# A change to a kernel

A Trainium2 kernel in Tile. Each change is traced through the code before it is run; then its result is given, and at the end why.

## The inputs

From the reference program:

~~~python
D_MODEL = 1024
BATCH = 1
SEQ = 512
DEPTH = 1
CHUNK = 64
Q_BLOCK = 128
D_FF = 2816
FFN_RES_WEIGHT = 0.5
ADA_SUBLAYERS = 3
ADA_WIDTH = ADA_SUBLAYERS * 3 * D_MODEL
MLA_HEADS = 8
MLA_Q_RANK = 256
MLA_KV_RANK = 128
MLA_NOPE = 64
MLA_ROPE = 32
MLA_V = 64
ROPE_THETA = 10000.0
CA_HEADS = 8
CA_HEAD_DIM = 64
CA_LEFT_CHUNKS = 8
CA_BAND = CA_LEFT_CHUNKS + 1
MAX_REL_DIST = 256
CA_WIDTH = CA_HEADS * CA_HEAD_DIM
MLA_OUT_WIDTH = MLA_HEADS * MLA_V
W_IN_COLS = MLA_Q_RANK + MLA_KV_RANK + MLA_ROPE + 3 * CA_WIDTH + 2 * D_MODEL
EPS = 1e-6
NEG_INF = -1e30
kernel_name = "hybrid_mla_chunkattn_macaron_adaln"
_drawn_inputs = setup_inputs
def setup_inputs(seed: int = 0) -> dict:
    key = jax.random.key(seed)
    ks = jax.random.split(key, 24)
    L, D = DEPTH, D_MODEL
    def w(k, shape, fan_in, mult=1.0):
        return jax.random.normal(k, shape, jnp.float32) * (mult * fan_in ** -0.5)
    def gain(k, shape):
        return 1.0 + 0.1 * jax.random.normal(k, shape, jnp.float32)
    offsets = jax.random.randint(ks[2], (BATCH, 1), 0, 64, dtype=jnp.int32) * CHUNK
    positions = offsets + jnp.arange(SEQ, dtype=jnp.int32)[None, :]
    return {
        "x": jax.random.normal(ks[0], (BATCH, SEQ, D), jnp.float32),
        "c": jax.random.normal(ks[1], (BATCH, D), jnp.float32),
        "positions": positions,
        "w_ada": w(ks[3], (L, D, ADA_WIDTH), D),
        "b_ada": 0.1 * jax.random.normal(ks[4], (L, ADA_WIDTH), jnp.float32),
        "ffn1_norm": gain(ks[5], (L, D)),
        "ffn1_w_in": w(ks[6], (L, D, 2 * D_FF), D),
        "ffn1_w_out": w(ks[7], (L, D_FF, D), D_FF),
        "mix_norm": gain(ks[8], (L, D)),
        "w_in": w(ks[9], (L, D, W_IN_COLS), D),
        "mla_q_norm": gain(ks[10], (L, MLA_Q_RANK)),
        "mla_w_uq": w(ks[11], (L, MLA_Q_RANK, MLA_HEADS * (MLA_NOPE + MLA_ROPE)), MLA_Q_RANK),
        "mla_kv_norm": gain(ks[12], (L, MLA_KV_RANK)),
        "mla_w_ukv": w(ks[13], (L, MLA_KV_RANK, MLA_HEADS * (MLA_NOPE + MLA_V)), MLA_KV_RANK),
        "rel_bias": 0.5 * jax.random.normal(ks[14], (L, 2 * MAX_REL_DIST + 1, CA_HEADS), jnp.float32),
        "w_branch_a": w(ks[15], (L, MLA_OUT_WIDTH, D), MLA_OUT_WIDTH),
        "w_branch_b": w(ks[16], (L, CA_WIDTH, D), CA_WIDTH),
        "w_out": w(ks[17], (L, D, D), D),
        "ffn2_norm": gain(ks[18], (L, D)),
        "ffn2_w_in": w(ks[19], (L, D, 2 * D_FF), D),
        "ffn2_w_out": w(ks[20], (L, D_FF, D), D_FF),
        "final_norm": gain(ks[21], (D,)),
    }
def setup_inputs(seed=0):
    import zlib
    import numpy as np
    out = dict(_drawn_inputs(seed))
    spreads = {}
    factors = {'mix_norm': 2.803, 'mla_q_norm': 8.0, 'mla_kv_norm': 3.27}
    for name, (base, spread) in spreads.items():
        noise = np.random.default_rng([zlib.crc32(name.encode()), seed]).standard_normal(out[name].shape)
        drawn = base * np.exp(spread * noise) if base else spread * noise
        out[name] = __import__('jax').numpy.asarray(drawn.astype(out[name].dtype))
    for name, factor in factors.items():
        out[name] = (out[name] * factor).astype(out[name].dtype)
    return out
~~~

## The kernel

This version passes the check below.

~~~python
import math
from contextlib import ExitStack
import numpy as np
import concourse.bass as bass
import concourse.tile as tile
from concourse import mybir
from concourse.masks import make_identity
F32 = mybir.dt.float32
F32R = mybir.dt.float32r
I32 = mybir.dt.int32
AF = mybir.ActivationFunctionType
ALU = mybir.AluOpType
AX = mybir.AxisListType
PSUM = bass.MemoryType.PSUM
P = 128
S = 512
D = 1024
NT = S // P
KT = D // P
FF = 2816
NF = FF // P
F0 = 3
HEADS = 8
NOPE, ROPE = 64, 32
QD = NOPE + ROPE
HROPE = ROPE // 2
LAT = 256 + 128 + 32
EPS = 1e-6
BIG = 1e30
MLA_SCALE = QD ** -0.5
CA_SCALE = 64 ** -0.5
COL_FFN1, COL_MIX, COL_FFN2, COL_Q, COL_KV, COL_C = 0, 8, 16, 24, 26, 27
COL_B = 35
EARLY = 2
NCOL = COL_B + 72
def split_bits(value, bits, parts):
    out = []
    for _ in range(parts - 1):
        _, e = math.frexp(value)
        q = 2.0 ** (e - bits)
        piece = math.floor(value / q) * q
        out.append(piece)
        value -= piece
    out.append(float(np.float32(value)))
    return out
class Head:
    def __init__(self, blk, h, scores, mask, v, out):
        self.blk, self.nc, self.h, self.scores_into, self.mask, self.out = blk, blk.nc, h, scores, mask, out
        self.probs = blk.sc4((P, 10 * P))
        self.st = blk.stat()
        self.v = v
        self.offs = [P * (qi * (qi + 1) // 2) for qi in range(NT)]
        self.pts = {}
    def scores(self, qi):
        nc = self.nc
        n, o = (qi + 1) * P, self.offs[qi]
        s = self.blk.bank("s")
        self.scores_into(s, qi, n)
        p = self.probs[:, o:o + n]
        low, tot, inv = (self.st[:, 4 * qi + i:4 * qi + i + 1] for i in range(3))
        nc.vector.tensor_tensor_reduce(
            p, s[:, :n], self.mask[:, (NT - 1 - qi) * P:], 1.0, 3.0e38, ALU.add, ALU.min, low)
        nc.scalar.activation(p, p, AF.Exp, scale=-1.0, bias=low, accum_out=tot)
        nc.vector.reciprocal(inv, tot)
        nc.vector.tensor_scalar(p, p, inv, None, op0=ALU.mult)
    def turn(self, kb):
        nc = self.nc
        n = (NT - kb) * P
        pt = self.blk.bank("t")
        for i, qi in enumerate(range(kb, NT)):
            o = self.offs[qi] + kb * P
            nc.tensor.transpose(pt[:, i * P:(i + 1) * P], self.probs[:, o:o + P], self.blk.ident)
        pair = self.blk.slot([P, 2, 512], F32R, "pt")
        ph, pl = pair[:, 0], pair[:, 1]
        nc.scalar.copy(ph[:, :n], pt[:, :n])
        nc.vector.tensor_tensor(pl[:, :n], pt[:, :n], ph[:, :n].bitcast(F32), op=ALU.subtract)
        self.pts[kb] = ph, pl
    def values(self, kb):
        mm = self.nc.tensor.matmul
        if kb == 0:
            self.vs = self.blk.v_parts(self.v, self.h)
            self.o = self.blk.bank("o")
        n = (NT - kb) * P
        for i, part in enumerate(self.pts[kb]):
            mm(self.o[:, kb * P:], self.vs[:, kb], part[:, :n], start=kb == 0 and i == 0, stop=kb == NT - 1 and i == 1)
    def finish(self):
        nc, blk, h = self.nc, self.blk, self.h
        o32, b = blk.o32[:, h // 2 % 2], (h % 2) * 64
        main, rest = slice(b, b + 64), slice(64 - b, 128 - b)
        nc.scalar.copy(o32[main], self.o[rest])
        nc.vector.tensor_tensor(o32[main], self.o[main], o32[main], op=ALU.add)
        if h % 2:
            self.out.append(blk.slot([P, 2, S], F32R, "o_hl"))
            blk.split(o32, self.out[-1][:, 0], self.out[-1][:, 1])
class Fill:
    def __init__(self, ahead):
        self.jobs, self.ready, self.run, self.ahead = [], [], None, ahead
    def add(self, prepare, run):
        self.jobs.append((prepare, run))
    def look(self, n):
        while self.jobs and len(self.ready) < n:
            prepare, run = self.jobs.pop(0)
            self.ready.append((run, prepare()))
    def __call__(self, n):
        while n > 0:
            if self.run is None:
                self.look(1)
                if not self.ready:
                    return
                run, units = self.ready.pop(0)
                self.run = run(units)
                self.look(self.ahead)
            try:
                next(self.run)
                n -= 1
            except StopIteration:
                self.run = None
    def drain(self):
        self(1 << 30)
class Block:
    def __init__(self, tc, io, ctx):
        self.tc, self.nc, self.io = tc, tc.nc, io
        nc = self.nc
        self.fix = ctx.enter_context(tc.tile_pool(name="fix", bufs=1))
        self.ring = ctx.enter_context(tc.tile_pool(name="ring", bufs=3))
        self.main = ctx.enter_context(tc.tile_pool(name="main", bufs=NF))
        self.ps = ctx.enter_context(tc.tile_pool(name="ps", bufs=2, space=PSUM))
        fix = self.fix
        self.x = fix.tile([P, NT, D], F32, tag="x16", name="x_sb")
        dram = ctx.enter_context(tc.tile_pool(name="dram", bufs=1, space=bass.MemoryType.DRAM))
        self.x_home = [dram.tile([P, D], F32, name=f"x_home{t}") for t in range(NT)]
        self.hH = fix.tile([P, KT, S], F32R, name="h_hi")
        self.hL = fix.tile([P, KT, S], F32R, name="h_lo")
        self.ident = fix.tile([P, P], F32, name="ident")
        self.ones = fix.tile([P, P], F32R, name="ones")
        self.cols = fix.tile([P, NCOL], F32, name="cols_sb")
        self.cact = fix.tile([P, KT], F32, name="cact")
        self.neghalf = fix.tile([P, 4], F32, name="neghalf")
        self.scale = [fix.tile([P, KT], F32, name=f"scale{i}") for i in range(3)]
        self.shift = [fix.tile([P, KT], F32, name=f"shift{i}") for i in range(3)]
        self.cos = fix.tile([P, NT, HROPE], F32, name="cos_sb")
        self.sin = fix.tile([P, NT, HROPE], F32, name="sin_sb")
        self.ss = fix.tile([P, NT, 2], F32, name="ss")
        self.rstd = fix.tile([P, NT], F32, name="rstd")
        make_identity(nc, self.ident)
        nc.gpsimd.memset(self.ones.bitcast(F32), 1.0)
        nc.gpsimd.memset(self.neghalf, -0.5)
    def bank(self, tag):
        return self.ps.tile([P, 512], F32, tag=tag, name="ps_" + tag, bufs={"mm": 3, "o": 1}.get(tag, 2))
    def slot(self, shape, dtype, name):
        return self.main.tile(list(shape), dtype, tag="slot", name=name, bufs=NF)
    def sc4(self, shape=(P, D), dtype=F32):
        return self.ring.tile(list(shape), dtype, tag="sc4", name="sc4")
    def raw(self, n, src):
        t = self.ring.tile([P, n], F32, tag="raw", name="raw", bufs=4)
        self.nc.sync.dma_start(t, src)
        return t
    def split(self, src, hi, lo, low_engine=None):
        nc = self.nc
        nc.scalar.copy(hi, src)
        (low_engine or nc.vector).tensor_tensor(lo, src, hi.bitcast(F32), op=ALU.subtract)
    def unit(self, n, src, low_engine=None, store=None):
        raw = self.raw(n, src)
        if store:
            hi, lo = (store([P, n], F32R, "w" + p) for p in "hl")
        else:
            hi = self.ring.tile([P, n], F32R, tag="wh", name="wh")
            lo = self.ring.tile([P, n], F32R, tag="wl", name="wl")
        self.split(raw, hi, lo, low_engine or self.low_engine)
        return hi, lo
    def mm3(self, ps, lhs, rhs, start, stop):
        (lh, ll), (rh, rl) = lhs, rhs
        mm = self.nc.tensor.matmul
        mm(ps, lh, rh, start=start, stop=False)
        mm(ps, lh, rl, start=False, stop=False)
        mm(ps, ll, rh, start=False, stop=stop)
    def rsqrt(self, out, mean):
        nc = self.nc
        n = mean.shape[-1]
        nc.gpsimd.tensor_tensor(out, mean, self.neghalf[:, :n], op=ALU.pow)
    def square_half(self, t, hf, junk):
        self.nc.scalar.activation(
            junk, self.x[:, t, hf * 512:(hf + 1) * 512], AF.Square,
            scale=1.0 / 32.0, accum_out=self.ss[:, t, hf:hf + 1])
    def token_rstd(self, t):
        nc = self.nc
        nc.vector.tensor_scalar(self.ss[:, t, 0:1], self.ss[:, t, 0:1], EPS, None, op0=ALU.add)
        nc.vector.tensor_tensor(self.ss[:, t, 0:1], self.ss[:, t, 0:1], self.ss[:, t, 1:2], op=ALU.add)
        self.rsqrt(self.rstd[:, t:t + 1], self.ss[:, t, 0:1])
    def norm_token(self, t, which, xn):
        nc = self.nc
        nc.vector.tensor_scalar(xn, self.x[:, t], self.rstd[:, t:t + 1], None, op0=ALU.mult)
        h32 = xn.rearrange("p (k c) -> p k c", k=KT)
        for g in range(2):
            pt = self.bank("t")
            for j in range(4):
                nc.tensor.transpose(pt[:, j * P:(j + 1) * P], xn[:, (4 * g + j) * P:(4 * g + j + 1) * P], self.ident)
            for j in range(4):
                k = 4 * g + j
                sc, sh = self.scale[which][:, k:k + 1], self.shift[which][:, k:k + 1]
                if j == 0:
                    nc.vector.tensor_scalar(h32[:, k], pt[:, j * P:(j + 1) * P], sc, sh, op0=ALU.mult, op1=ALU.add)
                else:
                    nc.scalar.activation(h32[:, k], pt[:, j * P:(j + 1) * P], AF.Identity, scale=sc, bias=sh)
        ts = slice(t * P, (t + 1) * P)
        self.split(h32, self.hH[:, :, ts], self.hL[:, :, ts])
    def ada_step(self, acc, j, w, first=False):
        if first:
            self.nc.vector.tensor_scalar(acc, w, self.cact[:, j:j + 1], None, op0=ALU.mult)
        else:
            self.nc.vector.scalar_tensor_tensor(acc, w, self.cact[:, j:j + 1], acc, op0=ALU.mult, op1=ALU.add)
    def ada_columns(self, acc, vec):
        nc = self.nc
        res = self.ring.tile([P, KT], F32, tag="adac", name="adac", bufs=2)
        for g in range(0, KT, 4):
            pt = self.bank("t")
            for j in range(4):
                nc.tensor.transpose(pt[:, j * P:(j + 1) * P], acc[:, (g + j) * P:(g + j + 1) * P], self.ident)
            nc.vector.tensor_reduce(res[:, g:g + 4], pt.rearrange("p (j c) -> p j c", j=4), axis=AX.X, op=ALU.add)
        b = COL_B + KT * vec
        nc.vector.tensor_tensor(res, res, self.cols[:, b:b + KT], op=ALU.add)
        return res
    def ada_rows(self, acc, out):
        nc = self.nc
        hi, lo = self.sc4(dtype=F32R), self.sc4(dtype=F32R)
        self.split(acc, hi, lo)
        for hf in range(2):
            cs = slice(hf * 512, (hf + 1) * 512)
            ps = self.bank("t")
            nc.tensor.matmul(ps, self.ones, hi[:, cs], start=True, stop=False)
            nc.tensor.matmul(ps, self.ones, lo[:, cs], start=False, stop=True)
            nc.scalar.mul(out[:, cs], ps, 0.5)
    def ada_vector(self, vec):
        io, nc = self.io, self.nc
        layer, kind = divmod(vec, 3)
        acc = self.main.tile([P, D], F32, tag="ada", name="ada_acc", bufs=1)
        if kind == 2:
            nc.gpsimd.memset(acc, 0.0)
            nc.scalar.dma_start(acc[0:1], io["b_ada"][:, vec * D:(vec + 1) * D])
        for j in range(KT):
            self.ada_step(acc, j, self.raw(D, io["w_ada"][j * P:(j + 1) * P, vec * D:(vec + 1) * D]), j == 0 and kind < 2)
            yield
        if kind == 2:
            self.gate[layer] = self.fix.tile([P, D], F32, tag="gate", name="gate_bc", bufs=2)
            self.ada_rows(acc, self.gate[layer])
        else:
            res = self.ada_columns(acc, vec)
            if kind == 0:
                nc.vector.tensor_copy(self.shift[layer], res)
            else:
                col = (COL_FFN1, COL_MIX, COL_FFN2)[layer]
                nc.vector.scalar_tensor_tensor(
                    self.scale[layer], res, 1.0, self.cols[:, col:col + KT], op0=ALU.add, op1=ALU.mult)
        yield
    def vectors(self, vecs):
        for vec in vecs:
            yield from self.ada_vector(vec)
    @staticmethod
    def advance(gen, n):
        for _ in range(n):
            next(gen, None)
    def rope_angles(self):
        nc, io = self.nc, self.io
        n = NT * HROPE
        work = self.sc4((P, 4, n))
        pos_i = self.ring.tile([P, NT], I32, tag="posi", name="pos_i", bufs=1)
        freq, pos = work[:, 3, :HROPE], work[:, 3, HROPE:HROPE + NT]
        nc.scalar.dma_start(pos_i, io["pos"])
        nc.scalar.dma_start(freq, io["freq"])
        nc.vector.tensor_copy(pos, pos_i)
        ang, q, r = (work[:, i] for i in range(3))
        for t in range(NT):
            nc.vector.tensor_scalar(ang[:, t * HROPE:(t + 1) * HROPE], freq, pos[:, t:t + 1], None, op0=ALU.mult)
        magic = 1.5 * 2.0 ** 23
        nc.vector.tensor_scalar(q, ang, 1.0 / (2.0 * math.pi), magic, op0=ALU.mult, op1=ALU.add)
        nc.vector.tensor_scalar(q, q, magic, None, op0=ALU.subtract)
        big = magic * 2.0 ** 11
        nc.vector.tensor_scalar(r, q, big, big, op0=ALU.add, op1=ALU.subtract)
        nc.vector.tensor_tensor(q, q, r, op=ALU.subtract)
        for piece in split_bits(2.0 * math.pi, 12, 4):
            for part in (r, q):
                nc.vector.scalar_tensor_tensor(ang, part, -piece, ang, op0=ALU.mult, op1=ALU.add)
        lim = 3.1415925
        nc.vector.tensor_scalar(ang, ang, lim, -lim, op0=ALU.min, op1=ALU.max)
        sin = self.sin.rearrange("p t f -> p (t f)")
        cos = self.cos.rearrange("p t f -> p (t f)")
        nc.scalar.activation(sin, ang, AF.Sin)
        nc.scalar.activation(q, ang, AF.Sin, scale=0.5)
        nc.vector.tensor_tensor(q, q, q, op=ALU.mult)
        nc.vector.tensor_scalar(cos, q, -2.0, 1.0, op0=ALU.mult, op1=ALU.add)
    def start(self):
        nc, io = self.nc, self.io
        nc.scalar.dma_start(self.cols, io["cols"])
        for t in range(NT):
            nc.sync.dma_start(self.x[:, t], io["x"][t * P:(t + 1) * P])
        nc.scalar.activation(self.cact, self.cols[:, COL_C:COL_C + KT], AF.Silu)
        gain, bsc = self.cols[:, COL_FFN1:COL_FFN1 + KT], self.cols[:, COL_B + KT:COL_B + 2 * KT]
        base = self.ring.tile([P, KT], F32, tag="adac", name="base", bufs=2)
        nc.vector.scalar_tensor_tensor(base, bsc, 1.0, gain, op0=ALU.add, op1=ALU.mult)
        xns = []
        for t in range(NT):
            xn = self.slot([P, D], F32, "xn0")
            nc.scalar.activation(xn, self.x[:, t], AF.Square, scale=1.0 / 32.0, accum_out=self.ss[:, t, 0:1])
            nc.vector.tensor_scalar(self.ss[:, t, 1:2], self.ss[:, t, 0:1], EPS, None, op0=ALU.add)
            self.rsqrt(self.rstd[:, t:t + 1], self.ss[:, t, 1:2])
            nc.vector.tensor_scalar(xn, self.x[:, t], self.rstd[:, t:t + 1], None, op0=ALU.mult)
            xns.append(xn)
        with self.tc.manual_schedule(engines={mybir.EngineType.PE, mybir.EngineType.SP, mybir.EngineType.DVE}):
            return self.first_units(xns, gain, base)
    def first_units(self, xns, gain, base):
        nc, io = self.nc, self.io
        ones = self.ones.bitcast(F32)[:, 0:1]
        banks = [self.bank(tag) for tag in ("mm", "mm", "mm", "o", "s", "s")]
        turned = [self.slot([P, 2, S], F32, "xn_t") for _ in range(KT // 2)]
        def turn(k):
            pt = self.bank("t")
            for t in range(NT):
                nc.tensor.transpose(pt[:, t * P:(t + 1) * P], xns[t][:, k * P:(k + 1) * P], self.ident)
            nc.scalar.copy(turned[k // 2][:, k % 2], pt)
        accs, units = {}, {}
        def load(k):
            parts = []
            for g in range(2):
                parts.append(self.slot([P, D], F32, "w_first"))
                nc.sync.dma_start(parts[-1], io["w_first"][k, g])
            units[k] = self.unit(2 * F0 * P, io["w1_first"][k], low_engine=nc.gpsimd)
            accs[k] = self.slot([P, 2 * P], F32, "ada0"), parts
        def steps(k, js):
            if k < KT:
                acc, parts = accs[k]
                for j in js:
                    self.ada_step(acc, j, parts[j // 4][:, j % 4 * 2 * P:(j % 4 + 1) * 2 * P], j == 0)
        def modulate(k, between):
            acc, _ = accs.pop(k)
            pa = self.bank("t")
            for i in range(2):
                nc.tensor.matmul(pa[:, i:i + 1], acc[:, i * P:(i + 1) * P], ones, start=True, stop=True)
            sh, sc = self.shift[0][:, k:k + 1], self.scale[0][:, k:k + 1]
            nc.vector.tensor_scalar(sh, pa[:, 0:1], self.cols[:, COL_B + k:COL_B + k + 1], None, op0=ALU.add)
            nc.vector.tensor_scalar(sc, pa[:, 1:2], gain[:, k:k + 1], base[:, k:k + 1], op0=ALU.mult, op1=ALU.add)
            h32 = self.sc4((P, S))
            nc.scalar.activation(h32, turned[k // 2][:, k % 2], AF.Identity, scale=sc, bias=sh)
            between()
            self.split(h32, self.hH[:, k], self.hL[:, k])
        def mms(k, unit, group):
            hi, lo = unit
            for i in group:
                cs = slice(i * P, (i + 1) * P)
                self.mm3(banks[i], (hi[:, cs], lo[:, cs]), (self.hH[:, k], self.hL[:, k]), k == 0, k == KT - 1)
        turn(0)
        load(0)
        load(1)
        load(2)
        steps(0, range(KT))
        modulate(0, lambda: steps(1, range(4)))
        for k in range(1, KT):
            turn(k)
        for j in range(4):
            steps(1, (j + 4,))
            steps(2, (j,))
        for k in range(KT):
            if k + 3 < KT:
                load(k + 3)
            pairs = [((k + 2, j + 4), (k + 3, j)) for j in range(4)]
            def ahead(js):
                for j in js:
                    for kk, jj in pairs[j]:
                        steps(kk, (jj,))
            mms(k, units[k], range(EARLY))
            if k < KT - 1:
                modulate(k + 1, lambda: ahead(range(2)))
                ahead(range(2, 4))
            mms(k, units[k], range(EARLY, 2 * F0))
        return banks
    def swiglu(self, psg, psu):
        nc = self.nc
        sc = self.sc4((P, 2, S))
        nc.scalar.activation(sc[:, 0], psg, AF.Silu)
        nc.vector.tensor_tensor(sc[:, 1], sc[:, 0], psu, op=ALU.mult)
        act = self.slot([P, 2, S], F32R, "act")
        self.split(sc[:, 1], act[:, 0], act[:, 1])
        return act
    def ffn_up(self, w1, fs, side, early=0):
        jobs = [(f, gu) for f in fs for gu in range(2)]
        ps, units, acts = {}, {}, []
        def mms(job, ns):
            hi, lo = units[job]
            for k in range(KT):
                cs = slice(k * P, (k + 1) * P)
                self.mm3(ps[job][:, ns], (hi[:, cs], lo[:, cs]), (self.hH[:, k, ns], self.hL[:, k, ns]),
                         k == 0, k == KT - 1)
        for i, job in enumerate(jobs):
            f, gu = job
            units[job] = self.unit(D, w1[f, gu])
            ps[job] = self.bank("o" if f % 2 and gu else "mm")
            if i < early:
                mms(job, slice(0, S // 2))
                if i < early - 1:
                    continue
                for late in jobs[:early]:
                    mms(late, slice(S // 2, S))
            else:
                mms(job, slice(0, S))
            while len(acts) < len(fs) and (fs[len(acts)], 1) in ps:
                n = fs[len(acts)]
                acts.append(self.swiglu(ps[n, 0], ps[n, 1]))
                side(n)
        return acts
    def down(self, lhs, nk, w2, gate, tail, after, store=None):
        nc = self.nc
        nu = nk // 2
        def mms(u, unit, t, ps):
            hi, lo = unit
            for j in range(2):
                k = 2 * u + j
                cs = slice(j * 512, (j + 1) * 512)
                self.mm3(ps[t], lhs(k, t), (hi[:, cs], lo[:, cs]), k == 0, k == nk - 1)
        for hf in range(2):
            cs = slice(hf * 512, (hf + 1) * 512)
            ps = [self.bank(tag) for tag in (("mm", "mm", "mm", "o") if hf else ("s", "s", "t", "t"))]
            held = []
            for u in range(nu):
                unit = self.unit(D, w2[hf][:, 2 * u:2 * u + 2], store=store if hf else None)
                if u < nu - (tail if hf else 1):
                    for t in range(NT):
                        mms(u, unit, t, ps)
                else:
                    held.append((u, unit))
            for t in range(NT):
                for u, unit in held:
                    mms(u, unit, t, ps)
                y32 = self.sc4()
                y = y32[:, cs]
                nc.vector.tensor_tensor(y, ps[t], gate[:, cs], op=ALU.mult)
                nc.vector.tensor_tensor(self.x[:, t, cs], self.x[:, t, cs], y, op=ALU.add)
                self.square_half(t, hf, y)
                if hf:
                    self.token_rstd(t)
                    after(t, y32)
    def v_parts(self, v, h):
        nc = self.nc
        vs = self.vs[:, h % 2]
        o = (h % 2) * 64
        for i in range(2):
            src, dst = v[i][:, :, h * 64:(h + 1) * 64], vs[:, 2 * i:2 * i + 2]
            hi, lo = dst[:, :, o:o + 64], dst[:, :, 64 - o:128 - o]
            nc.scalar.copy(hi, src)
            nc.gpsimd.tensor_tensor(lo, src, hi.bitcast(F32), op=ALU.subtract)
        return vs
    def projection(self, src, evacuate):
        def run(unit):
            hi, lo = unit
            ps = self.bank("mm")
            for k in range(KT):
                cs = slice(k * P, (k + 1) * P)
                self.mm3(ps, (hi[:, cs], lo[:, cs]), (self.hH[:, k], self.hL[:, k]), k == 0, k == KT - 1)
                if k == KT - 1:
                    evacuate(ps)
                yield
        self.fill.add(lambda: self.unit(D, src), run)
    def branch(self, o, src, evacuate):
        def run(unit, m0):
            hi, lo = unit
            for m in (m0, m0 + 1):
                ps = self.bank("mm")
                for k in range(4):
                    cs = slice((m - m0) * 512 + k * P, (m - m0) * 512 + (k + 1) * P)
                    self.mm3(ps, (hi[:, cs], lo[:, cs]), (o[k][:, 0], o[k][:, 1]), k == 0, k == 3)
                    if k == 3:
                        evacuate(m, ps)
                    yield
        return [(lambda m0=m0: self.unit(D, src[:, m0:m0 + 2]), lambda unit, m0=m0: run(unit, m0)) for m0 in range(0, KT, 2)]
    def stat(self):
        return self.main.tile([P, 16], F32, tag="stat", name="stat", bufs=4)
    def latents(self, t, wlat, lat_q, lat_kv, kpe):
        nc = self.nc
        ts = slice(t * P, (t + 1) * P)
        ps = self.bank("s")
        for k in range(KT):
            hi, lo = wlat[k // 2]
            cs = slice(k % 2 * LAT, (k % 2 + 1) * LAT)
            self.mm3(ps[:, :LAT], (self.hH[:, k, ts], self.hL[:, k, ts]), (hi[:, cs], lo[:, cs]), k == 0, k == KT - 1)
        st = self.stat()
        lat = self.sc4((P, 2, 384))
        nc.scalar.activation(lat[:, 0, :256], ps[:, :256], AF.Square, scale=1.0 / 16.0, accum_out=st[:, 0:1])
        nc.scalar.activation(lat[:, 0, 256:], ps[:, 256:384], AF.Square, accum_out=st[:, 1:2])
        nc.vector.tensor_scalar(st[:, 1:2], st[:, 1:2], 1.0 / 128.0, None, op0=ALU.mult)
        nc.vector.tensor_scalar(st[:, 0:2], st[:, 0:2], EPS, None, op0=ALU.add)
        self.rsqrt(st[:, 2:4], st[:, 0:2])
        nc.vector.tensor_scalar(lat[:, 0, :256], ps[:, :256], st[:, 2:3], None, op0=ALU.mult)
        nc.vector.tensor_scalar(lat[:, 0, 256:], ps[:, 256:384], st[:, 3:4], None, op0=ALU.mult)
        nc.scalar.copy(kpe[:, t], ps[:, 384:LAT])
        yield
        pt = self.bank("mm")
        for j in range(3):
            js = slice(j * P, (j + 1) * P)
            nc.tensor.transpose(pt[:, js], lat[:, 0, js], self.ident)
        for j in range(3):
            js = slice(j * P, (j + 1) * P)
            nc.scalar.mul(lat[:, 1, js], pt[:, js], self.cols[:, COL_Q + j:COL_Q + j + 1])
        both = lat[:, 1, :256].rearrange("p (j c) -> p j c", j=2)
        self.split(both, lat_q[0][:, :, ts], lat_q[1][:, :, ts])
        self.split(lat[:, 1, 256:], lat_kv[:, 0, ts], lat_kv[:, 1, ts])
    def rotate(self, v, cos, sin, shape):
        x1, x2 = v
        a, b, c, d = (self.rot[:, i, :math.prod(shape)] for i in range(4))
        if len(shape) > 1:
            a, b, c, d = (z.rearrange("p (h f) -> p h f", h=shape[0]) for z in (a, b, c, d))
        tt = self.nc.vector.tensor_tensor
        tt(a, x1, cos, op=ALU.mult)
        tt(b, x2, sin, op=ALU.mult)
        tt(c, x1, sin, op=ALU.mult)
        tt(d, x2, cos, op=ALU.mult)
        tt(x1, a, b, op=ALU.subtract)
        tt(x2, c, d, op=ALU.add)
    def mla_inputs(self, kpe):
        nc, io, fill = self.nc, self.io, self.fill
        wlat = []
        for u in range(4):
            raw = self.raw(2 * LAT, io["w_lat"][:, 2 * u:2 * u + 2])
            wlat.append([self.slot([P, 2 * LAT], F32R, "wlat") for _ in range(2)])
            self.split(raw, *wlat[-1])
        lat_q = [self.slot([P, 2, S], F32R, "lat_q") for _ in range(2)]
        lat_kv = self.slot([P, 2, S], F32R, "lat_kv")
        self.rot = self.main.tile([P, 4, HEADS * HROPE], F32, tag="ada", name="rot", bufs=1)
        groups = ((0, 512), (512, 256))
        wq_tiles = [self.slot([P, 2, 512], F32R, "wq") for _ in range(3)]
        wq = [[(wq_tiles[k], slice(0, 512)), (wq_tiles[2], slice(k * 256, (k + 1) * 256))] for k in range(2)]
        wkv = [self.slot([P, 2, 512], F32R, "wkv") for _ in range(2)]
        for k in range(2):
            raw = self.raw(768, io["w_uq"][:, k])
            for (tile_, cs), (o, n) in zip(wq[k], groups):
                self.split(raw[:, o:o + n], tile_[:, 0, cs], tile_[:, 1, cs])
        raw = self.raw(D, io["w_ukv"])
        for g in range(2):
            self.split(raw[:, g * 512:(g + 1) * 512], wkv[g][:, 0], wkv[g][:, 1])
        q_tok, k_tok, v_a = [], [], []
        def queries(t):
            ts = slice(t * P, (t + 1) * P)
            q_tok.append(self.slot([P, HEADS * QD], F32, "q_tok"))
            q = q_tok[t]
            for g, (o, n) in enumerate(groups):
                ps = self.bank("mm")
                for k in range(2):
                    tile_, cs = wq[k][g]
                    self.mm3(ps[:, :n], (lat_q[0][:, k, ts], lat_q[1][:, k, ts]), (tile_[:, 0, cs], tile_[:, 1, cs]),
                             k == 0, k == 1)
                nc.scalar.mul(q[:, o:o + n], ps[:, :n], -MLA_SCALE)
            v = q.rearrange("p (h d) -> p h d", h=HEADS)
            cos = self.cos[:, t].unsqueeze(1).to_broadcast([P, HEADS, HROPE])
            sin = self.sin[:, t].unsqueeze(1).to_broadcast([P, HEADS, HROPE])
            self.rotate((v[:, :, NOPE:NOPE + HROPE], v[:, :, NOPE + HROPE:]), cos, sin, [HEADS, HROPE])
        def keys_values(t):
            ts = slice(t * P, (t + 1) * P)
            for g, (dst, name) in enumerate(((k_tok, "k_tok"), (v_a, "v_a"))):
                if t % 2 == 0:
                    dst.append(self.slot([P, 2, 512], F32, name))
                ps = self.bank("mm")
                self.mm3(ps, (lat_kv[:, 0, ts], lat_kv[:, 1, ts]), (wkv[g][:, 0], wkv[g][:, 1]), True, True)
                nc.scalar.copy(dst[t // 2][:, t % 2], ps)
        parts = []
        for t in range(NT):
            nc.scalar.dma_start(self.x_home[t], self.x[:, t])
            parts.append(self.latents(t, wlat, lat_q, lat_kv, kpe))
        first = lambda t: next(parts[t])
        def second(t):
            next(parts[t], None)
            self.rotate((kpe[:, t, :HROPE], kpe[:, t, HROPE:]), self.cos[:, t], self.sin[:, t], [HROPE])
        first(0)
        first(1)
        second(0)
        first(2)
        second(1)
        queries(0)
        keys_values(0)
        first(3)
        second(2)
        queries(1)
        keys_values(1)
        fill(2)
        second(3)
        queries(2)
        keys_values(2)
        fill(2)
        queries(3)
        keys_values(3)
        fill(3)
        return q_tok, k_tok, v_a
    def ca_pair(self, pr):
        nc, io = self.nc, self.io
        pair = []
        def evacuate(kind, ps):
            if not kind:
                pair.append([self.slot([P, 2, S], F32R, "ca_q")])
            else:
                pair[0] += [self.slot([P, 2, S], F32R, "ca_k") for _ in range(2)]
            for i in range(2):
                m, o = slice(i * 64, i * 64 + 64), slice(64 - i * 64, 128 - i * 64)
                if kind == 0:
                    q = pair[0][0][:, i]
                    nc.scalar.mul(q[m], ps[m], -CA_SCALE)
                    nc.vector.scalar_tensor_tensor(
                        q[o], ps[m], -CA_SCALE, q[m].bitcast(F32), op0=ALU.mult, op1=ALU.subtract)
                else:
                    kh, kl = pair[0][1 + i][:, 0], pair[0][1 + i][:, 1]
                    nc.scalar.copy(kh[m], ps[m])
                    nc.scalar.copy(kh[o], ps[m])
                    nc.vector.tensor_tensor(kl[m], ps[m], kh[m].bitcast(F32), op=ALU.subtract)
                    nc.vector.tensor_tensor(kl[o], ps[m], kh[m].bitcast(F32), op=ALU.subtract)
        for kind in range(2):
            self.projection(io["w_ca"][kind, pr], lambda ps, kind=kind: evacuate(kind, ps))
        return pair
    def ca_values(self, v_b):
        nc, io = self.nc, self.io
        def run(units, c):
            for t in range(NT):
                ts = slice(t * P, (t + 1) * P)
                ps = self.bank("mm")
                for k in range(KT):
                    hi, lo = units[k // 4]
                    cs = slice(k % 4 * 256, (k % 4 + 1) * 256)
                    self.mm3(ps[:, :256], (self.hH[:, k, ts], self.hL[:, k, ts]), (hi[:, cs], lo[:, cs]), k == 0, k == KT - 1)
                    if k == KT - 1:
                        nc.scalar.copy(v_b[t // 2][:, t % 2, c * 256:(c + 1) * 256], ps[:, :256])
                    yield
        for c in range(2):
            self.fill.add(lambda c=c: [self.unit(D, io["w_cav"][c][:, 4 * u:4 * u + 4]) for u in range(2)],
                          lambda units, c=c: run(units, c))
    def cycle(self, cur, nxt, steps):
        fill = self.fill
        if nxt:
            nxt = nxt()
        fill(steps[0])
        cur.turn(0)
        fill(steps[1])
        cur.turn(1)
        if nxt:
            nxt.scores(0)
            nxt.scores(1)
        fill(steps[2])
        cur.values(0)
        if nxt:
            nxt.scores(2)
        fill(steps[3])
        cur.turn(2)
        cur.values(1)
        fill(steps[4])
        if nxt:
            nxt.scores(3)
        cur.turn(3)
        fill(steps[5])
        cur.values(2)
        fill(steps[6])
        cur.values(3)
        cur.finish()
        return nxt
    def mix(self, after):
        nc = self.nc
        self.fill = Fill(2)
        with self.tc.manual_schedule(engines={mybir.EngineType.PE}):
            merged = self.attention()
        self.low_engine = nc.vector
        self.x = self.fix.tile([P, NT, D], F32, tag="x16", name="x_back")
        for t in range(NT):
            nc.scalar.dma_start(self.x[:, t], self.x_home[t])
        def lhs(k, t):
            ts = slice(t * P, (t + 1) * P)
            return merged[k][:, 0, ts], merged[k][:, 1, ts]
        self.down(lhs, KT, self.io["w_out"], self.gate[1], KT // 2, after, store=self.slot)
    def attention(self):
        nc, io, fill = self.nc, self.io, self.fill
        gate = []
        def gate_a(m, ps):
            if not gate:
                gate.append(self.fix.tile([P, KT, S], F32, tag="x16", name="gate_a"))
            nc.scalar.activation(gate[0][:, m], ps, AF.Tanh, scale=0.5)
        pairs = [self.ca_pair(0)]
        for m in range(KT):
            self.projection(io["w_gate"][0, m], lambda ps, m=m: gate_a(m, ps))
        kpe = self.main.tile([P, NT, ROPE], F32, tag="kpe", name="kpe", bufs=1)
        q_tok, k_tok, v_a = self.mla_inputs(kpe)
        self.low_engine = nc.gpsimd
        masks = self.slot([P, 2, 512], F32, "masks")
        self.vs = self.slot([P, 2, NT, P], F32R, "vs")
        self.o32 = self.slot([P, 2, 512], F32, "o32")
        zmask = masks[:, 0]
        nc.gpsimd.memset(zmask, 0.0)
        nc.gpsimd.memset(zmask[:64, 448:], BIG)
        kT = self.slot([P, 2, S], F32R, "kT")
        qT = self.slot([P, 2, S], F32R, "qT")
        pk = self.bank("t")
        for t in range(NT):
            nc.tensor.transpose(pk[:ROPE, t * P:(t + 1) * P], kpe[:, t], self.ident)
        nc.scalar.copy(kT[NOPE:QD, 0], pk[:ROPE])
        nc.vector.tensor_tensor(kT[NOPE:QD, 1], pk[:ROPE], kT[NOPE:QD, 0].bitcast(F32), op=ALU.subtract)
        o_a, o_b = [], []
        kh, kl = kT[:, 0], kT[:, 1]
        qh, ql = qT[:QD, 0], qT[:QD, 1]
        def mla_head(h):
            pq, pk = self.bank("t"), self.bank("t")
            for t in range(NT):
                ts = slice(t * P, (t + 1) * P)
                nc.tensor.transpose(pq[:QD, ts], q_tok[t][:, h * QD:(h + 1) * QD], self.ident)
            for t in range(NT):
                ts = slice(t * P, (t + 1) * P)
                nc.tensor.transpose(pk[:NOPE, ts], k_tok[t // 2][:, t % 2, h * NOPE:(h + 1) * NOPE], self.ident)
            nc.scalar.copy(qh, pq[:QD])
            nc.vector.tensor_tensor(ql, pq[:QD], qh.bitcast(F32), op=ALU.subtract)
            nc.scalar.copy(kh[:NOPE], pk[:NOPE])
            nc.vector.tensor_tensor(kl[:NOPE], pk[:NOPE], kh[:NOPE].bitcast(F32), op=ALU.subtract)
            def scores(s, qi, n):
                qs = slice(qi * P, (qi + 1) * P)
                self.mm3(s[:, :n], (qh[:, qs], ql[:, qs]), (kh[:QD, :n], kl[:QD, :n]), True, True)
            return Head(self, h, scores, zmask, v_a, o_a)
        def ca_head(h):
            while not pairs[h // 2] or len(pairs[h // 2][0]) < 3:
                fill(1)
            q, *ks = pairs[h // 2][0]
            k = ks[h % 2]
            bias = masks[:, (h + 1) % 2]
            nc.scalar.dma_start(bias, io["rel"][h])
            nc.gpsimd.tensor_scalar(bias, bias, -1.0, 0.0, op0=ALU.mult, op1=ALU.add)
            nc.gpsimd.memset(bias[:64, 448:], BIG)
            def scores(s, qi, n):
                qs = slice(qi * P, (qi + 1) * P)
                nc.tensor.matmul(s[:, :n], q[:, h % 2, qs], k[:, 0, :n], start=True, stop=False)
                nc.tensor.matmul(s[:, :n], q[:, h % 2, qs], k[:, 1, :n], start=False, stop=True)
            return Head(self, h, scores, bias, v_b, o_b)
        cur = mla_head(0)
        fill(5)
        for qi in range(NT):
            cur.scores(qi)
            fill(1 if qi < NT - 1 else 3)
        for h in range(1, HEADS):
            cur = self.cycle(cur, lambda: mla_head(h), (2, 2, 1, 1, 2, 1, 1))
        v_b = [self.slot([P, 2, 512], F32, "v_b") for _ in range(2)]
        self.ca_values(v_b)
        pairs.append(self.ca_pair(1))
        def gated_a(m, ps):
            nc.vector.scalar_tensor_tensor(gate[0][:, m], gate[0][:, m], 1.0, ps, op0=ALU.add, op1=ALU.mult)
        ya = self.branch(o_a, io["w_br_a"], gated_a)
        fill.jobs += ya[:1]
        pairs += [self.ca_pair(2), self.ca_pair(3)]
        fill.jobs += ya[1:]
        cur = self.cycle(cur, lambda: ca_head(0), (3, 3, 4, 4, 6, 6, 6))
        fill(48)
        for h in range(1, HEADS):
            cur = self.cycle(cur, lambda: ca_head(h), (1, 1, 2, 2, 1, 2, 1))
        merged = {}
        tbs = {}
        def gate_b(m, ps):
            tbs[m] = self.sc4((P, 2, 512))
            nc.scalar.activation(tbs[m][:, 0], ps, AF.Tanh, scale=0.5)
        def merge(m, ps):
            tb = tbs.pop(m)
            nc.vector.scalar_tensor_tensor(tb[:, 1], tb[:, 0], 1.0, ps, op0=ALU.add, op1=ALU.mult)
            nc.gpsimd.tensor_tensor(tb[:, 0], tb[:, 1], gate[0][:, m], op=ALU.add)
            merged[m] = self.slot([P, 2, S], F32R, "merged")
            self.split(tb[:, 0], merged[m][:, 0], merged[m][:, 1])
        yb = self.branch(o_b, io["w_br_b"], merge)
        for m in range(KT):
            self.projection(io["w_gate"][1, m], lambda ps, m=m: gate_b(m, ps))
            if m % 2:
                fill.jobs.append(yb[m // 2])
        self.cycle(cur, None, (3, 2, 2, 2, 2, 2, 0))
        fill.drain()
        return merged
    def build(self):
        nc, io = self.nc, self.io
        self.gate = {}
        self.low_engine = nc.vector
        banks = self.start()
        acts = [self.swiglu(banks[2 * i], banks[2 * i + 1]) for i in range(F0)]
        self.rope_angles()
        gen = self.vectors((2, 4, 3, 5, 7, 6))
        acts += self.ffn_up(io["w1a"], range(F0, NF), lambda f: self.advance(gen, 3))
        self.advance(gen, 99)
        def lhs(k, t):
            ts = slice(t * P, (t + 1) * P)
            return acts[k][:, 0, ts], acts[k][:, 1, ts]
        self.down(lhs, NF, io["w2a"], self.gate[0], 3, lambda t, xn: self.norm_token(t, 1, xn))
        self.mix(lambda t, xn: self.norm_token(t, 2, xn))
        fin = self.fix.tile([P, D], F32, tag="gate", name="final_gain", bufs=2)
        nc.scalar.dma_start(fin, io["final"].to_broadcast([P, D]))
        def finish(t, o32):
            for hf in range(2):
                cs = slice(hf * 512, (hf + 1) * 512)
                nc.vector.scalar_tensor_tensor(
                    o32[:, cs], self.x[:, t, cs], self.rstd[:, t:t + 1], fin[:, cs], op0=ALU.mult, op1=ALU.mult)
                nc.sync.dma_start(io["out"][t * P:(t + 1) * P, cs], o32[:, cs])
        gen = self.vectors((8,))
        acts[:] = self.ffn_up(io["w1b"], range(NF), lambda f: self.advance(gen, f >= 4), early=3)
        self.advance(gen, 99)
        self.down(lhs, NF, io["w2b"], self.gate[2], 3, finish)
def emit(tc, io):
    with ExitStack() as ctx:
        Block(tc, io, ctx).build()
def pack(inputs):
    a = {k: np.asarray(v) for k, v in inputs.items()}
    c = np.ascontiguousarray
    out = {}
    out["x"] = c(a["x"][0])
    col = lambda v: v.reshape(-1, P).T
    out["cols"] = c(np.concatenate([
        col(a["ffn1_norm"][0]), col(a["mix_norm"][0]), col(a["ffn2_norm"][0]),
        col(a["mla_q_norm"][0]), col(a["mla_kv_norm"][0]), col(a["c"][0]), col(a["b_ada"][0])], axis=1))
    out["pos"] = c(a["positions"][0].reshape(NT, P).T)
    freq = [float.fromhex(s) for s in FREQ]
    out["freq"] = c(np.broadcast_to(np.array(freq, np.float32), (P, HROPE)))
    wa, ba = a["w_ada"][0], a["b_ada"]
    out["w_ada"], out["b_ada"] = c(wa), c(ba)
    out["w_first"] = c(wa[:, :2 * D].reshape(2, 4, P, 2, KT, P).transpose(4, 0, 2, 1, 3, 5).reshape(KT, 2, P, 4 * 2 * P))
    for tag, n in (("a", "ffn1"), ("b", "ffn2")):
        w1 = a[n + "_w_in"][0].reshape(KT, P, 2, NF, P)
        out["w1" + tag] = c(w1.transpose(3, 2, 1, 0, 4).reshape(NF, 2, P, D))
        if tag == "a":
            out["w1_first"] = c(w1[:, :, :, :F0].transpose(0, 1, 3, 2, 4).reshape(KT, P, 2 * F0 * P))
        w2 = a[n + "_w_out"][0].reshape(NF, P, 2, 512)
        out["w2" + tag] = c(w2.transpose(2, 1, 0, 3))
    w = a["w_in"][0]
    kmaj = lambda m: m.reshape(KT, P, -1).transpose(1, 0, 2)
    out["w_lat"] = c(kmaj(w[:, :LAT]))
    tiles = lambda m: m.reshape(KT, P, -1, P).transpose(2, 1, 0, 3).reshape(-1, P, D)
    out["w_ca"] = c(np.stack([tiles(w[:, LAT:LAT + 512]), tiles(w[:, LAT + 512:LAT + 1024])]))
    out["w_cav"] = c(kmaj(w[:, LAT + 1024:LAT + 1536]).reshape(P, KT, 2, 256).transpose(2, 0, 1, 3))
    g0 = LAT + 1536
    out["w_gate"] = c(np.stack([tiles(w[:, g0:g0 + D]), tiles(w[:, g0 + D:g0 + 2 * D])]))
    out["w_uq"] = c(a["mla_w_uq"][0].reshape(2, P, 768).transpose(1, 0, 2))
    kv = a["mla_w_ukv"][0].reshape(P, HEADS, 2, 64)
    out["w_ukv"] = c(kv.transpose(0, 2, 1, 3).reshape(P, D))
    r = a["rel_bias"][0][::-1]
    r = np.pad(r, ((511 - 256, 0), (0, 0)), mode="edge").T
    out["rel"] = c(np.stack([r[:, P - 1 - p:P - 1 - p + S] for p in range(P)], axis=1))
    for n in ("a", "b"):
        out["w_br_" + n] = c(a["w_branch_" + n][0].reshape(4, P, KT, P).transpose(1, 2, 0, 3).reshape(P, KT, 512))
    out["w_out"] = c(a["w_out"][0].reshape(KT, P, 2, 512).transpose(2, 1, 0, 3))
    out["final"] = c(a["final_norm"][None])
    return out
FREQ = (
    "0x1.000000p+0", "0x1.1feb34p-1", "0x1.43d136p-2", "0x1.6c310ep-3", "0x1.99999ap-4", "0x1.ccab86p-5",
    "0x1.030dc4p-5", "0x1.235a72p-6", "0x1.47ae14p-7", "0x1.708938p-8", "0x1.9e7c6ep-9", "0x1.d22a50p-10",
    "0x1.0624dep-10", "0x1.26d42cp-11", "0x1.4b96bep-12", "0x1.74eea6p-13",
)
def kernel(**inputs):
    import concourse.bacc as bacc
    from concourse.bass_utils import run_bass_kernel_spmd
    nc = bacc.Bacc("TRN2", target_bir_lowering=False, num_devices=1)
    arrays = pack(inputs)
    io = {}
    for name, v in arrays.items():
        io[name] = nc.dram_tensor(name, v.shape, mybir.dt.from_np(v.dtype), kind="ExternalInput").ap()
    io["out"] = nc.dram_tensor("out", (S, D), F32, kind="ExternalOutput").ap()
    with tile.TileContext(nc) as tc:
        emit(tc, io)
    r = run_bass_kernel_spmd(nc, [arrays], core_ids=[0])
    return r.results[0]["out"].reshape(1, S, D)
~~~

## The check

Each version is built for the chip and then run in the instruction-level simulator with its race detector on. The run must end, and the outputs must be finite and agree with the reference within bounds. A version can fail by a data race, a semaphore race, a deadlock, NaN or inf, wrong values, a read of memory that it has not written, or a refusal by the build. The simulator fills memory that was never written with NaN and refuses most reads of bytes that still belong to an earlier tile. Tile gives a tile its slot at its first write; tiles of one tag take their slots in the order in which the code first writes them, while other ready work may be reordered; a deadlock over slots is found when the kernel is built. The race detector takes semaphore waits and drains, with what follows from them, as order. Queue order serves between TensorE's matmuls and transposes, except in the row-tile case below; on another engine it does not order a compute instruction's write after an earlier compute instruction's read, whatever the distance. It also counts as data races, when nothing orders them, two engines on one PSUM bank and 32-partition quadrant, reads included; two matmuls from different row tiles of one tiling mode into one bank and quadrant; and two Pool instructions in which different Q7 cores both read or both write the same 16 partitions, the cores being counted from each operand's start partition. A wait on an engine's compute instruction covers its earlier compute instructions. Most reads of SBUF or PSUM bytes last written under another tensor's name are refused, padding included.

## Change 1, to the kernel above

~~~diff
--- before.py
+++ after.py
@@ -31,7 +31,7 @@
 CA_SCALE = 64 ** -0.5
 COL_FFN1, COL_MIX, COL_FFN2, COL_Q, COL_KV, COL_C = 0, 8, 16, 24, 26, 27
 COL_B = 35
-EARLY = 2
+EARLY = 1
 NCOL = COL_B + 72
 def split_bits(value, bits, parts):
     out = []
@@ -291,76 +291,112 @@
     def start(self):
         nc, io = self.nc, self.io
         nc.scalar.dma_start(self.cols, io["cols"])
-        for t in range(NT):
-            nc.sync.dma_start(self.x[:, t], io["x"][t * P:(t + 1) * P])
-        nc.scalar.activation(self.cact, self.cols[:, COL_C:COL_C + KT], AF.Silu)
+        engines = {getattr(mybir.EngineType, e) for e in ("PE", "SP", "DVE", "Activation", "Pool")}
+        with self.tc.manual_schedule(engines=engines):
+            return self.first_units()
+    def first_units(self):
+        nc, io = self.nc, self.io
+        ones = self.ones.bitcast(F32)[:, 0:1]
         gain, bsc = self.cols[:, COL_FFN1:COL_FFN1 + KT], self.cols[:, COL_B + KT:COL_B + 2 * KT]
         base = self.ring.tile([P, KT], F32, tag="adac", name="base", bufs=2)
-        nc.vector.scalar_tensor_tensor(base, bsc, 1.0, gain, op0=ALU.add, op1=ALU.mult)
-        xns = []
-        for t in range(NT):
-            xn = self.slot([P, D], F32, "xn0")
-            nc.scalar.activation(xn, self.x[:, t], AF.Square, scale=1.0 / 32.0, accum_out=self.ss[:, t, 0:1])
-            nc.vector.tensor_scalar(self.ss[:, t, 1:2], self.ss[:, t, 0:1], EPS, None, op0=ALU.add)
-            self.rsqrt(self.rstd[:, t:t + 1], self.ss[:, t, 1:2])
-            nc.vector.tensor_scalar(xn, self.x[:, t], self.rstd[:, t:t + 1], None, op0=ALU.mult)
-            xns.append(xn)
-        with self.tc.manual_schedule(engines={mybir.EngineType.PE, mybir.EngineType.SP, mybir.EngineType.DVE}):
-            return self.first_units(xns, gain, base)
-    def first_units(self, xns, gain, base):
-        nc, io = self.nc, self.io
-        ones = self.ones.bitcast(F32)[:, 0:1]
         banks = [self.bank(tag) for tag in ("mm", "mm", "mm", "o", "s", "s")]
         turned = [self.slot([P, 2, S], F32, "xn_t") for _ in range(KT // 2)]
-        def turn(k):
-            pt = self.bank("t")
-            for t in range(NT):
-                nc.tensor.transpose(pt[:, t * P:(t + 1) * P], xns[t][:, k * P:(k + 1) * P], self.ident)
-            nc.scalar.copy(turned[k // 2][:, k % 2], pt)
-        accs, units = {}, {}
-        def load(k):
+        xns = [self.slot([P, D], F32, "xn0") for _ in range(NT)]
+        accs, raws, units, pts, pas = {}, {}, {}, {}, {}
+        def load_ada(k):
             parts = []
             for g in range(2):
                 parts.append(self.slot([P, D], F32, "w_first"))
                 nc.sync.dma_start(parts[-1], io["w_first"][k, g])
-            units[k] = self.unit(2 * F0 * P, io["w1_first"][k], low_engine=nc.gpsimd)
             accs[k] = self.slot([P, 2 * P], F32, "ada0"), parts
+        def load_w(k):
+            raws[k] = self.raw(2 * F0 * P, io["w1_first"][k])
+        def split_w(k):
+            hi = self.ring.tile([P, 2 * F0 * P], F32R, tag="wh", name="wh")
+            lo = self.ring.tile([P, 2 * F0 * P], F32R, tag="wl", name="wl")
+            self.split(raws.pop(k), hi, lo, nc.gpsimd)
+            units[k] = hi, lo
         def steps(k, js):
             if k < KT:
                 acc, parts = accs[k]
                 for j in js:
                     self.ada_step(acc, j, parts[j // 4][:, j % 4 * 2 * P:(j % 4 + 1) * 2 * P], j == 0)
-        def modulate(k, between):
+        def turn(k, ts=range(NT)):
+            if k not in pts:
+                pts[k] = self.bank("t")
+            for t in ts:
+                nc.tensor.transpose(pts[k][:, t * P:(t + 1) * P], xns[t][:, k * P:(k + 1) * P], self.ident)
+        def keep(k):
+            nc.scalar.copy(turned[k // 2][:, k % 2], pts.pop(k))
+        def gather(k):
             acc, _ = accs.pop(k)
-            pa = self.bank("t")
+            pas[k] = self.bank("t")
             for i in range(2):
-                nc.tensor.matmul(pa[:, i:i + 1], acc[:, i * P:(i + 1) * P], ones, start=True, stop=True)
+                nc.tensor.matmul(pas[k][:, i:i + 1], acc[:, i * P:(i + 1) * P], ones, start=True, stop=True)
+        def vectors(k):
+            pa = pas.pop(k)
             sh, sc = self.shift[0][:, k:k + 1], self.scale[0][:, k:k + 1]
             nc.vector.tensor_scalar(sh, pa[:, 0:1], self.cols[:, COL_B + k:COL_B + k + 1], None, op0=ALU.add)
             nc.vector.tensor_scalar(sc, pa[:, 1:2], gain[:, k:k + 1], base[:, k:k + 1], op0=ALU.mult, op1=ALU.add)
+            return sc, sh
+        def modulate(k, src, sc, sh, between=None):
             h32 = self.sc4((P, S))
-            nc.scalar.activation(h32, turned[k // 2][:, k % 2], AF.Identity, scale=sc, bias=sh)
-            between()
+            nc.scalar.activation(h32, src, AF.Identity, scale=sc, bias=sh)
+            if between:
+                between()
             self.split(h32, self.hH[:, k], self.hL[:, k])
         def mms(k, unit, group):
             hi, lo = unit
             for i in group:
                 cs = slice(i * P, (i + 1) * P)
                 self.mm3(banks[i], (hi[:, cs], lo[:, cs]), (self.hH[:, k], self.hL[:, k]), k == 0, k == KT - 1)
-        turn(0)
-        load(0)
-        load(1)
-        load(2)
+        def square(t):
+            nc.scalar.activation(xns[t], self.x[:, t], AF.Square, scale=1.0 / 32.0, accum_out=self.ss[:, t, 0:1])
+        def rstd(t):
+            nc.vector.tensor_scalar(self.ss[:, t, 1:2], self.ss[:, t, 0:1], EPS, None, op0=ALU.add)
+            self.rsqrt(self.rstd[:, t:t + 1], self.ss[:, t, 1:2])
+        def normed(t):
+            nc.vector.tensor_scalar(xns[t], self.x[:, t], self.rstd[:, t:t + 1], None, op0=ALU.mult)
+        load_ada(0)
+        for t in range(NT):
+            nc.sync.dma_start(self.x[:, t], io["x"][t * P:(t + 1) * P])
+        load_w(0)
+        for k in range(1, 4):
+            load_ada(k)
+            load_w(k)
+        nc.scalar.activation(self.cact, self.cols[:, COL_C:COL_C + KT], AF.Silu)
+        nc.vector.scalar_tensor_tensor(base, bsc, 1.0, gain, op0=ALU.add, op1=ALU.mult)
+        for t in range(NT):
+            square(t)
         steps(0, range(KT))
-        modulate(0, lambda: steps(1, range(4)))
-        for k in range(1, KT):
-            turn(k)
-        for j in range(4):
-            steps(1, (j + 4,))
-            steps(2, (j,))
+        rstd(0)
+        rstd(1)
+        gather(0)
+        normed(0)
+        rstd(2)
+        sc, sh = vectors(0)
+        normed(1)
+        turn(0, (0, 1))
+        turn(1, (0, 1))
+        normed(2)
+        rstd(3)
+        normed(3)
+        turn(0, (2, 3))
+        modulate(0, pts.pop(0), sc, sh)
+        split_w(0)
+        turn(1, (2, 3))
+        keep(1)
+        for j in range(KT):
+            steps(1, (j,))
+        turn(2)
+        keep(2)
+        split_w(1)
+        turn(3)
+        keep(3)
         for k in range(KT):
-            if k + 3 < KT:
-                load(k + 3)
+            if 4 <= k + 3 < KT:
+                load_ada(k + 3)
+                load_w(k + 3)
             pairs = [((k + 2, j + 4), (k + 3, j)) for j in range(4)]
             def ahead(js):
                 for j in js:
@@ -368,8 +404,15 @@
                         steps(kk, (jj,))
             mms(k, units[k], range(EARLY))
             if k < KT - 1:
-                modulate(k + 1, lambda: ahead(range(2)))
+                gather(k + 1)
+                sc, sh = vectors(k + 1)
+                modulate(k + 1, turned[(k + 1) // 2][:, (k + 1) % 2], sc, sh, lambda: ahead(range(2)))
                 ahead(range(2, 4))
+            if 4 <= k + 4 < KT:
+                turn(k + 4)
+                keep(k + 4)
+            if k + 2 < KT:
+                split_w(k + 2)
             mms(k, units[k], range(EARLY, 2 * F0))
         return banks
     def swiglu(self, psg, psu):
~~~

### Trace

1. Hunks in order.
 - `EARLY = 2` becomes 1: only the split of the six `mms` groups moves.
 - `start`: x loads, `cact`, `base`, squares and norms move into `first_units`. `manual_schedule` now holds PE, SP, DVE, Activation and Pool.
 - `first_units`: `load` becomes `load_ada`, `load_w` and `split_w`. `turn` is split from `keep`; `modulate` is split into `gather`, `vectors` and `modulate`. `square`, `rstd` and `normed` are new helpers. Tags touched: "slot" (22 buffers), "raw" (4), "wh"/"wl" (3), "sc4" (3), PSUM "t" (2).
 - Prologue: rewritten, including its calls to `steps`.
 - Loop: `load_ada`/`load_w` for k+3 from 4 on, `gather`/`vectors`/`modulate` for k+1, `turn`/`keep` for k+4, `split_w` for k+2. The line `pairs = [((k + 2, j + 4), (k + 3, j)) for j in range(4)]` is unchanged.

2. `EARLY`: `mms(k, units[k], range(EARLY))` covers group 0 and `range(EARLY, 2 * F0)` covers 1 to 5. Each bank still gets k = 0 with start and k = 7 with stop, and each group has its own bank. Nothing is lost.

3. Does PSUM "t" with two buffers lock up under fixed PE order? Order of first writes: gather(0), turn(0), turn(1), turn(2), turn(3), then in the loop gather(1), turn(4), gather(2) and so on. turn(1) needs the bank of gather(0), read by `vectors(0)`. On DVE, `vectors(0)` follows steps(0), rstd(0), rstd(1), normed(0) and rstd(2), all fed by ACT squares, x loads and the Pool `pow`. None of them waits on turn(1). turn(2) needs `modulate(0, pts.pop(0), ...)` on ACT to have read bank 0; that needs turn(0, (2, 3)), earlier on PE. turn(3) needs keep(1), after turn(1, (2, 3)). gather(1) needs keep(2), turn(4) needs keep(3). Every release precedes its demand in code, so no cycle appears.

4. Raw and weight rings. load_w(0..3) fill the four raw buffers. load_w(4) at k = 0 needs raw 0, released by split_w(0) in the prologue. load_w(5) needs raw 1, released by split_w(1). load_w(7) at k = 3 needs raw 3, read by split_w(3) at k = 1. For wh/wl, split_w(0), (1), (2) fill three; split_w(3) at k = 1 needs unit 0 free, last read by the second `mms` of k = 0. split_w(7) at k = 5 needs unit 4, finished at k = 4. These rings advance.

5. Slots, by first write: w_first of 0 to 3 take eight, the xns four (12), acc 0 one (13), turned[0] (14), acc 1 (15), turned[1] (16), then w_first of 4 (18). Acc 2 and acc 3 follow at k = 0 (20), turned[2] (21). At k = 1, load_ada(5) takes two more, of which one must reuse a slot; acc 0 and w_first of 0 are long finished. At k = 3 a strict rotation would give acc 6 the slot of xn 0, released by turn(7). turn(7) comes after gather(4) on PE and waits on keep(6) for its bank, not on acc 6. No slot deadlock is seen.

6. turned[0] half 0: keep(0) is no longer called. Is that half read? `modulate(0, pts.pop(0), sc, sh)` reads PSUM directly, and the loop reads turned for k + 1 = 1 to 7, starting at half 1 of turned[0]. The unwritten half has no reader. ACT reading PSUM into SBUF is a permitted operand.

7. Who writes each ada accumulator first? `ada_step` with j == 0 does `tensor_scalar(acc, w, ...)`, a plain write. Any other j does `scalar_tensor_tensor(acc, w, self.cact[...], acc, ...)`, which reads acc. So each k needs j = 0 first, then 1 to 7.
 - k = 0: `steps(0, range(KT))`, complete.
 - k = 1: `for j in range(KT): steps(1, (j,))`, j = 0 to 7, complete.
 - k = 2: the removed prologue had `steps(2, (j,))` for j = 0 to 3 beside `steps(1, (j + 4,))`. The new prologue has only the k = 1 call.

8. Does the loop supply the missing steps? Trip k = 0: pairs are ((2, 4), (3, 0)), ((2, 5), (3, 1)), ((2, 6), (3, 2)), ((2, 7), (3, 3)). So k = 2 gets 4 to 7 only, and k = 3 gets 0 to 3. Trip k = 1: (3, 4..7) and (4, 0..3). Middle trip k = 3: (5, 4..7) and (6, 0..3). Trip k = 5: (7, 4..7), while (8, j) is stopped by `if k < KT`. Trip k = 6 stops both. Every k from 3 on gets eight; nothing gives k = 2 its first four.

9. What does the first DVE operation on acc 2 then read? It is `steps(2, (4,))`, inside `between()` of modulate(1). Its in1 is `acc`, the tile made by `self.slot([P, 2 * P], F32, "ada0")` in load_ada(2). `load_ada` writes only the `w_first` parts; no memset or DMA touches acc. This instruction is both the first write, which gives the slot, and a read of the same 256 columns. If the slot is fresh, its contents are the NaN fill; if reused, they belong to an earlier tile such as acc 0. Either way the bytes were never written under this name.

10. Would it matter downstream if tolerated? gather(2) sums acc 2 over partitions into shift and scale of column block 2, feeding all FFN1 sums through hH/hL. Even zeros there would drop half of the adaLN product for that block, so no benign outcome exists.

11. Remaining places. `pas.pop`, `pts.pop` and `raws.pop` each match one entry. hH/hL are written by split(k+1) before mms(k+1). The base tile is written before `vectors(0)` in DVE order. cols and the Pool constants are written before their readers and tracked by Tile. No earlier fault is seen.

12. Weighing: the schedule appears to build, with banks, rings and slots moving. The missing `steps(2, 0..3)` is certain on every schedule and is met in trip k = 0. The nearest rivals are NaN, if the fresh fill were only noticed as a value, and wrong numbers, if stale bytes were let through. The forecast is failure by a read of memory that nothing has written for that tile.

Verdict before the run: it reads memory that it has not written, or goes out of bounds (chance of passing: 2 in 100).

### Result

The version read memory that it had not written, or went out of bounds.

~~~text
RuntimeError: Attempt to read data for sbuf tensor ada0_137 (id: 43) accessed memory that's uninitialized
~~~

## Trying a fix

Step 8 found it: `ada0_137` is likely the `ada0` tile of k = 2, whose first DVE operation, j = 4, reads it unwritten. The prologue must supply `steps(2, range(4))`, as the removed `steps(2, (j,))` did; the loop's `pairs` already assume it, and k = 3 to 7 are complete.

~~~diff
--- before.py
+++ after.py
@@ -389,4 +389,5 @@
         for j in range(KT):
             steps(1, (j,))
+        steps(2, range(4))
         turn(2)
         keep(2)
~~~

The j = 0 step writes accumulator 2 without reading it, and trip 0 then adds j = 4 to 7. The operands, `w_first` of 2 and `cact`, are loaded or computed earlier. Accumulator 2 now takes its slot before turned[1], as the 16th of 22, so the total of slots is unchanged and later reuse falls on finished tiles. The main remaining risk is a fault in the reordered five-engine schedule that the first failure hid. Chance of passing: 88 in 100.

The patched version passed the check.

The run confirms that the missing first four steps were the fault and that no second one lay behind it in the simulator; the patched version was not run on a chip. The patch cures the fault: it adds the lost work with only the waits that this work needs, and keeps the five-engine schedule and every part of the change. It does not bring back the old alternation with k = 1. Inside the loop over `steps(1, (j,))`, `steps(2, (j,))` for j below 4 would serve too.

## Why change 1 failed

An accumulator's first instruction must overwrite it. In `ada_step` only `first` does so, and each `steps` call sets it at j == 0. Before the change, the prologue's `steps(2, (j,))` for j = 0 to 3 protected k = 2, whose rest comes from `pairs`. By the code a chip would be harmed too (not run): whatever the slot held would stand in for four products, making shift and scale of column block 2 wrong.

The trace in hindsight. The forecast was right. Steps 7 to 9 decided it. Steps 4 and 5 are false in their trips: `if 4 <= k + 3 < KT:` first holds at k = 1, so `load_w(4)` and `load_ada(4)` come at k = 1, not k = 0, `load_ada(5)` at k = 2, not k = 1, and `load_w(7)` at k = 4, not k = 3. The slot order of step 5 holds up to turned[1] (16); then acc 2 (17), acc 3 (18) and turned[2] (19) follow, and w_first of 4 (21) only at k = 1. Acc 4 (22) takes the last slot there, so both tiles of `load_ada(5)`, not one, must reuse a slot. Step 3 is wrong that squares, x loads and `pow` feed all that precedes `vectors(0)` on DVE: `steps(0)` is fed by the w_first loads and `cact`, which do not wait on turn(1) either. A strict rotation would therefore give the slot of xn 0 to the second w_first of 7 at k = 4, not to acc 6 at k = 3; turn(7), at k = 3, still releases it before that, so the finding of no slot deadlock is unchanged. Step 9 left fresh or reused open. The patched version's pass settles the doubts of steps 3 to 5 over slots and banks in the simulator.

To carry over. When a prologue and a pipelined loop share an accumulation, list every index each unit receives from both after editing either, and check that the overwriting first step still comes before the first accumulating one.
